# A change to a kernel

A Trainium2 kernel in raw Bass. Each change is traced through the code before it is run; then its result is given, and at the end why.

## The inputs

From the reference program:

~~~python
D_MODEL = 2048
BATCH = 1
SEQ = 256
DEPTH = 1
CHUNK = 64
QBLOCK = 128
EPS = 1e-6
MLA_HEADS = 8
MLA_NOPE = 128
MLA_ROPE = 64
MLA_V = 128
MLA_QK = MLA_NOPE + MLA_ROPE
Q_LORA = 512
KV_LORA = 256
ROPE_THETA = 10000.0
DSA_HEADS = 8
DSA_HD = 128
IDX_HEADS = 16
IDX_HD = 64
DSA_TOPK = 256
REL_BUCKETS = 32
REL_MAX_DIST = 128
PEER_HEADS = 8
PEER_NKEYS = 128
PEER_EXPERTS = PEER_NKEYS * PEER_NKEYS
PEER_DKEY = 256
PEER_TOPK = 16
MIX_WIDTH = MLA_HEADS * MLA_V + DSA_HEADS * DSA_HD
IN_SPLITS = (Q_LORA, KV_LORA, MLA_ROPE,
             DSA_HEADS * DSA_HD, DSA_HEADS * DSA_HD, DSA_HEADS * DSA_HD,
             IDX_HEADS * IDX_HD, IDX_HD, IDX_HEADS)
IN_WIDTH = sum(IN_SPLITS)
IN_OFFSETS = tuple(int(o) for o in np.cumsum(IN_SPLITS)[:-1])
kernel_name = "hybrid_mla_dsa_peer_block"
_drawn_inputs = setup_inputs
def setup_inputs(seed: int = 0) -> dict:
    key = jax.random.key(seed)
    ks = jax.random.split(key, 20)
    f32 = jnp.float32
    def nrm(k, shape, scale):
        return jax.random.normal(k, shape, f32) * scale
    def gain(k, shape):
        return 1.0 + 0.01 * jax.random.normal(k, shape, f32)
    return {
        "x": nrm(ks[0], (BATCH, SEQ, D_MODEL), 1.0),
        "g_attn": gain(ks[1], (DEPTH, D_MODEL)),
        "w_in": nrm(ks[2], (DEPTH, D_MODEL, IN_WIDTH), D_MODEL ** -0.5),
        "g_cq": gain(ks[3], (DEPTH, Q_LORA)),
        "g_ckv": gain(ks[4], (DEPTH, KV_LORA)),
        "w_uq": nrm(ks[5], (DEPTH, Q_LORA, MLA_HEADS * MLA_QK), Q_LORA ** -0.5),
        "w_ukv": nrm(ks[6], (DEPTH, KV_LORA, MLA_HEADS * (MLA_NOPE + MLA_V)), KV_LORA ** -0.5),
        "g_mla_q": gain(ks[7], (DEPTH, MLA_QK)),
        "g_mla_k": gain(ks[8], (DEPTH, MLA_QK)),
        "g_dsa_q": gain(ks[9], (DEPTH, DSA_HD)),
        "g_dsa_k": gain(ks[10], (DEPTH, DSA_HD)),
        "rel_bias": nrm(ks[11], (REL_BUCKETS, DSA_HEADS), 0.5),
        "w_o": nrm(ks[12], (DEPTH, MIX_WIDTH, D_MODEL), MIX_WIDTH ** -0.5),
        "g_ffn": gain(ks[13], (DEPTH, D_MODEL)),
        "w_pq": nrm(ks[14], (DEPTH, D_MODEL, PEER_HEADS * PEER_DKEY), D_MODEL ** -0.5),
        "sub_keys": nrm(ks[15], (DEPTH, PEER_HEADS, 2, PEER_NKEYS, PEER_DKEY // 2), (PEER_DKEY // 2) ** -0.5),
        "u_tab": nrm(ks[16], (DEPTH, PEER_EXPERTS, D_MODEL), D_MODEL ** -0.5),
        "v_tab": nrm(ks[17], (DEPTH, PEER_EXPERTS, D_MODEL), PEER_HEADS ** -0.5),
    }
def setup_inputs(seed=0):
    import zlib
    import numpy as np
    out = dict(_drawn_inputs(seed))
    spreads = {}
    factors = {'g_cq': 8.0,
     'g_ckv': 7.848,
     'g_mla_q': 8.0,
     'g_mla_k': 8.0,
     'g_dsa_q': 41.918,
     'g_dsa_k': 42.111,
     'g_ffn': 24.16,
     'rel_bias': 6.302}
    for name, (base, spread) in spreads.items():
        noise = np.random.default_rng([zlib.crc32(name.encode()), seed]).standard_normal(out[name].shape)
        drawn = base * np.exp(spread * noise) if base else spread * noise
        out[name] = __import__('jax').numpy.asarray(drawn.astype(out[name].dtype))
    for name, factor in factors.items():
        out[name] = (out[name] * factor).astype(out[name].dtype)
    return out
~~~

## The kernel

This version passes the check below. Parts that the changes do not touch are left out, as marked.

~~~python
import math
from contextlib import ExitStack
import concourse.bass as bass
import numpy as np
from concourse import mybir
def build_block(nc, io):
    F32 = mybir.dt.float32
    F32R = mybir.dt.float32r
    U32 = mybir.dt.uint32
    ALU = mybir.AluOpType
    ACT = mybir.ActivationFunctionType
    AX = mybir.AxisListType.X
    ds = bass.ds
    P = 128
    SEQ, D = io["x"].shape
    TT = SEQ // P
    KD = D // P
    IN_W = io["w_in"].shape[1]
    QL, CKV, ROPE = 512, 256, 64
    NH, NOPE, HD = 8, 128, 128
# ... lines 21 to 23 left out
    TOPK, NKEY = 16, 128
    EPS = 1e-6
    MASKED, REMOVED = -1.0e30, -3.0e38
# ... lines 27 to 29 left out
    O_VD = O_KD + NH * HD
    O_QI = O_VD + NH * HD
    O_KI = O_QI + IH * ID
# ... lines 33 to 39 stand in the diff
    B_IN = 0
    B_WO = B_IN + U_IN
    B_PQ = B_WO + U_WO
    B_U = B_PQ + U_PQ
    B_V = B_U + 2 * NKEY
    B_END = B_V + 2 * NKEY
    with ExitStack() as ctx:
        def sb(name, shape, dt=F32):
            return ctx.enter_context(nc.sbuf_tensor(name, shape, dt))
        def sem(name):
            return ctx.enter_context(nc.semaphore(name))
        acts = sb("acts", [P, NKEY * SEQ])
# ... lines 52 to 59 stand in the diff
        iota = sb("iota", [P, P])
        eps = sb("eps", [P, 1])
        gains = sb("gains", [P, 2 * KD + 10])
        slotT = sb("slotT", [P, 3, SEQ])
        early = sb("early", [P, 1536])
        stat = sb("stat", [P, 288])
        ps = ctx.enter_context(nc.psum_tensor("ps", [P, 8, 512], F32))
        G_ATTN, G_FFN, G_CQ, G_CKV, G_MQ, G_MK, G_DQ, G_DK = 0, KD, 2 * KD, 2 * KD + 4, 2 * KD + 6, 2 * KD + 7, 2 * KD + 8, 2 * KD + 9
        ckvT = early[:, 0:512].rearrange("p (k t) -> p k t", k=2)
        chunk_mask = early[:, 512:1024].rearrange("p (b s) -> p b s", b=TT)
        kpad = early[:, 1024:1280].rearrange("p (r d) -> p r d", r=2)
        rope_tab = early[:, 1280:1408].rearrange("p (f b c) -> p f b c", f=2, b=TT)
        rope_gain = early[:, 1408:1536].rearrange("p (f c) -> p f c", f=2)
# ... lines 73 to 78 stand in the diff
        A_WU = TT * IN_W
        w_uq = region(A_WU, 6144).rearrange("p (k n) -> p k n", k=4)
        w_ukv = region(A_WU + 6144, 4096).rearrange("p (k n) -> p k n", k=2)
        head_view = lambda at, n=8: region(at, n * SEQ).rearrange("p (h t) -> p h t", h=n)
# ... lines 83 to 101 left out
        probT = [proj[1][:, O_KD + 512 * i:O_KD + 512 * i + 512] for i in range(2)]
        bias_vec = region(A_WU, 512)
        xs = [region(D * b, D) for b in range(TT)]
# ... lines 105 to 123 stand in the diff
        ss_kr = stat[:, 12:14]
        ss_h = stat[:, 16:80].rearrange("p (b k h) -> p b k h", b=TT, k=4)
        rs_h = stat[:, 80:144].rearrange("p (b k h) -> p b k h", b=TT, k=4)
        j_max, j_nmax = stat[:, 144:176], stat[:, 176:208]
# ... lines 128 to 134 stand in the diff
        x_root, xn_done, xT_mm, hThi_done, hTlo_done = sem("x_root"), sem("xn_done"), sem("xT_mm"), sem("hThi_done"), sem("hTlo_done")
        proj_done = sem("proj_done")
        c_root, cn_done, cT_mm, cT_done, up_mm, up_done = sem("c_root"), sem("cn_done"), sem("cT_mm"), sem("cT_done"), sem("up_mm"), sem("up_done")
        sq_done, red_done, ss_done, h_root = sem("sq_done"), sem("red_done"), sem("ss_done"), sem("h_root")
        tok_ready, headT_mm, headT_done = sem("tok_ready"), sem("headT_mm"), sem("headT_done")
        dot_mm, relu_done, acc_done = sem("dot_mm"), sem("relu_done"), sem("acc_done")
# ... lines 141 to 147 stand in the diff
        JOBS = [(g, pr, b) for g in range(2) for pr in range(NH // 2) for b in range(TT)]
        kv_h = [kv[b].rearrange("p (h d) -> p h d", h=NH) for b in range(TT)]
        qm_h = [qm[b].rearrange("p (h d) -> p h d", h=NH) for b in range(TT)]
# ... lines 151 to 176 left out
        def width(n):
            return 512 if not isinstance(n, int) or n < N_IN - 1 else LAST_W
        @block.sync
# ... lines 180 to 186 stand in the diff
                sp.dma_start(dst, src).then_inc(raw_ready[j % NRAW], 16)
            sp.dma_start(acts[:, 0:TT * D].rearrange("p (b d) -> p b d", b=TT), io["x"].rearrange("(b p) d -> p b d", p=P)).then_inc(x_in, 16)
            sp.dma_start(ident[:, :], io["ident"]).then_inc(const_in, 16)
            sp.dma_start(eps[:, :], io["eps"]).then_inc(gain_in, 16)
            sp.dma_start(gains[:, :], io["gains"]).then_inc(gain_in, 16)
# ... lines 192 to 221 left out
        def _(pool):
# ... lines 223 to 229 left out
            pool.dma_start(io["bias_scratch"], acts[0:8, A_WU:A_WU + 512].unsqueeze(1).to_broadcast([8, P, 512])).then_inc(vec_out, 16)
            pool.wait_ge(vec_out, 16)
            for b in range(TT):
                first = SEQ - 1 - b * P
# ... lines 234 to 237 left out
            pool.wait_ge(ylo_done, len(JOBS))
            pool.dma_start(acts[:, 0:TT * D].rearrange("p (b d) -> p b d", b=TT), io["x"].rearrange("(b p) d -> p b d", p=P)).then_inc(x_back, 16)
            pool.dma_start(subk, io["sub_keys"]).then_inc(subk_in, 16)
# ... lines 241 to 247 stand in the diff
            links = [0]
            def link(*ins):
                for i in ins:
# ... lines 251 to 262 stand in the diff
            def norm_hi(first, gain):
                for k in range(KD):
                    act.wait_ge(xT_mm, first + k + 1)
                    nc.scalar.activation(hT_hi[:, k, :], ps[:, k % 8, 0:SEQ], ACT.Copy,
                                         scale=gains[:, gain + k:gain + k + 1]).then_inc(hThi_done, 1)
            act.wait_ge(x_in, 16)
            act.wait_ge(gain_in, 32)
# ... lines 270 to 282 stand in the diff
            in_block(1, 1)
            with act.Fori(1, N_IN // 2 - 1) as i:
                in_block(i * 2, 0)
                in_block(i * 2 + 1, 1)
            in_block(N_IN - 2, 0)
            in_block(N_IN - 1, 1)
            proj_out(N_IN - 1, 1)
            act.wait_ge(proj_done, N_IN)
# ... lines 291 to 323 left out
            for c in range(TT * IH // 2):
                S = P * (c // (IH // 2) + 1)
# ... lines 326 to 329 left out
            def exps(j):
                S = P * (JOBS[j][2] + 1)
                act.wait_ge(logit_done, j + 1)
                for hh in range(2):
                    part = logit[j % 2][:, hh * S:hh * S + S]
                    ins = nc.scalar.activation(part, part, ACT.Exp, bias=j_nmax[:, 2 * j + hh:2 * j + hh + 1],
                                               accum_out=j_sum[:, 2 * j + hh:2 * j + hh + 1])
                ins.then_inc(exp_done, 1)
            def probT_out(j):
                S = P * (JOBS[j][2] + 1)
# ... lines 340 to 362 left out
            def chunk_pair(i, base, out):
                for j in range(4):
                    split_hi(i * 4 + (base + j), j)
                    if j == 1 and not (isinstance(i, int) and i == 0):
                        out(i * 2 - 1, 1)
# ... lines 368 to 374 stand in the diff
                chunk_pair(i, B_PQ, queries_out)
            queries_out(15, 1)
            for g in range(8):
# ... lines 378 to 401 stand in the diff
            with act.Fori(1, NKEY // 2) as i:
                expert_pair(i)
        @block.vector
        def _(dve):
            links = [0]
            V = nc.vector
            def link(*ins):
                for i in ins:
# ... lines 410 to 418 stand in the diff
                for b in range(TT):
                    V.tensor_scalar(xn[b], xs[b], rs_x[:, b:b + 1], None, ALU.mult).then_inc(xn_done, 1)
            def norm_lo(nth, gain):
                for k in range(KD):
                    dve.wait_ge(hThi_done, nth * KD + k + 1)
                    V.scalar_tensor_tensor(hT_lo[:, k, :], ps[:, k % 8, 0:SEQ], gains[:, gain + k:gain + k + 1],
                                           hT_hi[:, k, :].bitcast(F32), ALU.mult, ALU.subtract).then_inc(hTlo_done, 1)
            link(V.memset(kpad, 0.0))
            dve.wait_ge(vec_mm, 1)
            V.tensor_copy(acts[0:8, A_WU:A_WU + 512], ps[0:8, 7, :]).then_inc(vec_ready, 1)
            norm_scale(0)
            norm_lo(0, G_ATTN)
            with dve.Fori(0, (N_IN - 1) * 2) as i:
# ... lines 432 to 438 stand in the diff
                V.tensor_scalar(proj[b][:, O_CQ:O_CQ + QL], proj[b][:, O_CQ:O_CQ + QL], rs_c[:, b:b + 1], None, ALU.mult).then_inc(cn_done, 1)
                V.tensor_scalar(proj[b][:, O_CKV:O_CKV + CKV], proj[b][:, O_CKV:O_CKV + CKV], rs_c[:, 2 + b:3 + b], None, ALU.mult).then_inc(cn_done, 1)
            for i, (src, bank, banks, b, kind) in enumerate(SQUARES):
# ... lines 442 to 444 left out
                V.tensor_reduce(ss_h[:, b, kind, :], sq, AX, ALU.add).then_inc(red_done, 1)
            dve.wait_ge(red_done, len(SQUARES))
            for b in range(TT):
                V.tensor_scalar(ss_h[:, b, 1, :], ss_h[:, b, 1, :], ss_kr[:, b:b + 1], None, ALU.add).then_inc(ss_done, 1)
# ... lines 449 to 454 left out
            for b in range(TT):
# ... lines 456 to 466 left out
                half = ROPE // 2
# ... lines 468 to 495 left out
            for c in range(TT * IH // 2):
                b, pr = c // (IH // 2), c % (IH // 2)
                S = P * (b + 1)
# ... lines 499 to 511 left out
            for b in range(TT):
                S = P * (b + 1)
# ... lines 514 to 520 left out
            def logits(j):
                g, pr, b = JOBS[j]
                S = P * (b + 1)
# ... lines 524 to 527 left out
                for hh in range(2):
                    h = 2 * pr + hh
                    add = bias[b][:, h, 0:S] if g else chunk_mask[:, b, 0:S]
# ... lines 531 to 534 left out
            def normalise(j):
                S = P * (JOBS[j][2] + 1)
                dve.wait_ge(exp_done, j + 1)
                link(V.reciprocal(j_rec[:, 2 * j:2 * j + 2], j_sum[:, 2 * j:2 * j + 2]))
                for hh in range(2):
                    part = logit[j % 2][:, hh * S:hh * S + S]
                    ins = V.tensor_scalar(part, part, j_rec[:, 2 * j + hh:2 * j + hh + 1], None, ALU.mult)
                ins.then_inc(prob_done, 1)
            def y_lo(j):
# ... lines 544 to 546 left out
                V.tensor_tensor(hT_lo[:, k:k + 2, b * P:b * P + P], ps[:, 4 + j % 2, 0:256].rearrange("p (h t) -> p h t", h=2),
                                hT_hi[:, k:k + 2, b * P:b * P + P].bitcast(F32), ALU.subtract).then_inc(ylo_done, 1)
            for step in range(len(JOBS) + 2):
                if step < len(JOBS):
                    logits(step)
                if 1 <= step <= len(JOBS):
                    normalise(step - 1)
# ... lines 554 to 560 stand in the diff
            for n in range(D // 512):
                for j in range(8):
                    split_lo(B_WO + 8 * n + j, j)
# ... lines 564 to 567 left out
            residual(D // 512 - 1)
            norm_scale(1)
            norm_lo(1, G_FFN)
# ... lines 571 to 624 stand in the diff
                    V.tensor_scalar(hot0[k], iota[:, :], slotT_flat[:, ds(g * 4 + k, 1)], slotT_flat[:, ds(g * 4 + (k + 2 * SEQ), 1)],
                                    ALU.is_equal, ALU.mult).then_inc(hot_done, 1)
            def gate(g, par):
# ... lines 628 to 645 stand in the diff
                        dve.wait_ge(ehi_done, i * 2 + (j // 2 + 1))
                        V.tensor_tensor(elo[j // 2][:, :], acts[:, ds(i * (2 * SEQ) + (j // 2) * SEQ, SEQ)], ehi[j // 2][:, :].bitcast(F32),
                                        ALU.subtract).then_inc(elo_done, 1)
                    split_lo(i * 4 + (B_V + j), j)
# ... lines 650 to 656 stand in the diff
        @block.tensor
        def _(pe):
            mm = nc.tensor.matmul
            pe.wait_ge(hot_in, 32)
            mm(ps[0:8, 7, :], acts[0:32, A_BIAS + 512:A_BIAS + 520], acts[0:32, A_BIAS:A_BIAS + 512], start=True, stop=True).then_inc(vec_mm, 1)
            def norm_transpose(nth):
                pe.wait_ge(xn_done, TT * nth + TT)
                for k in range(KD):
                    if k == 7 and nth == 0:
                        pe.wait_ge(vec_ready, 1)
                    if k >= 8:
                        pe.wait_ge(hTlo_done, nth * KD + k - 7)
                    for b in range(TT):
                        ins = nc.tensor.transpose(ps[:, k % 8, b * P:b * P + P], xn[b][:, k * P:k * P + P], ident[:, :])
                    ins.then_inc(xT_mm, 1)
# ... lines 672 to 689 stand in the diff
            with pe.Fori(1, N_IN // 2 - 1) as i:
                for par in range(2):
                    pe.wait_ge(proj_done, i * 2 + (par - 1))
                    tall_block(0, i * 2 + par, par, 512)
            for n in (N_IN - 2, N_IN - 1):
# ... lines 695 to 697 left out
            for k in range(6):
                off = O_CQ + P * k if k < 4 else O_CKV + P * (k - 4)
                for b in range(TT):
                    ins = nc.tensor.transpose(ps[:, k, b * P:b * P + P], proj[b][:, off:off + P], ident[:, :])
# ... lines 702 to 704 left out
            for g in range(14):
# ... lines 706 to 709 left out
                for k in range(ks):
                    ins = mm(ps[:, g % 8, :], src[:, k, b * P:b * P + P], w[:, k, :], start=k == 0, stop=k == ks - 1)
                ins.then_inc(up_mm, 1)
            pe.wait_ge(h_root, 4)
            for g, (srcs, dst, gain, need) in enumerate(GROUPS):
# ... lines 715 to 717 left out
                for i, src in enumerate(srcs):
                    ins = nc.tensor.transpose(ps[:, g % 8, i * P:i * P + P], src, ident[:, :])
                ins.then_inc(headT_mm, 1)
            pe.wait_ge(headT_done, len(GROUPS))
            for c in range(TT * IH // 2):
                b, pr = c // (IH // 2), c % (IH // 2)
                S = P * (b + 1)
                if c >= 2:
                    pe.wait_ge(relu_done, c - 1)
                for r in range(2):
                    ins = mm(ps[:, 6 + c % 2, r * S:r * S + S], qiT[:, pr, b * P:b * P + P], kiT[:, r, 0:S], start=True, stop=True)
                ins.then_inc(dot_mm, 1)
            def products(j):
                g, pr, b = JOBS[j]
                S = P * (b + 1)
# ... lines 733 to 735 left out
                for hh in range(2):
                    h = 2 * pr + hh
                    out = ps[:, j % 2, hh * S:hh * S + S]
                    if g == 0:
                        mm(out, qTn[:, h, t], kTn[:, h, 0:S], start=True, stop=False)
                        ins = mm(out, qTr[:, h, t], kTr[:, pr, 0:S], start=False, stop=True)
                    else:
                        ins = mm(out, qdT[:, h, t], kdT[:, h, 0:S], start=True, stop=True)
                ins.then_inc(logit_mm, 1)
            def prob_transpose(j):
# ... lines 746 to 749 left out
                for i in range(2 * (b + 1)):
                    ins = nc.tensor.transpose(ps[:, 2 + j % 2, i * P:i * P + P], logit[j % 2][:, i * P:i * P + P], ident[:, :])
                ins.then_inc(pT_mm, 1)
            def values(j):
# ... lines 754 to 757 left out
                for hh in range(2):
                    h = 2 * pr + hh
                    for s in range(b + 1):
                        v = proj[s][:, O_VD + h * HD:O_VD + h * HD + HD] if g else kv_h[s][:, h, NOPE:NOPE + HD]
                        i = hh * (b + 1) + s
                        ins = mm(ps[:, 4 + j % 2, hh * P:hh * P + P], v, probT[j % 2][:, i * P:i * P + P], start=s == 0, stop=s == b)
# ... lines 764 to 772 left out
            tall_block(B_WO, 0, 0, 512)
            tall_block(B_WO, 1, 1, 512)
            for n in (2, 3):
                pe.wait_ge(x2_done, TT * (n - 1))
# ... lines 777 to 797 stand in the diff
                wide_pair(i, B_PQ, qr_done)
            pe.wait_ge(qr_done, 16)
            pe.wait_ge(subk_in, 16)
            for g in range(8):
                b, q = g // 4, g % 4
                if g >= 4:
                    pe.wait_ge(score_done, g - 3)
                for i in range(4):
# ... lines 806 to 845 stand in the diff
            expert_pair(NKEY // 2 - 1, False, True)
    return nc
# ... lines 848 to 852 left out
def shape_constants(seq):
    half, chunk, tiles = 32, 64, seq // 128
# ... lines 855 to 862 left out
    made = {
        "ident": np.eye(128), "iota": np.tile(np.arange(128), (128, 1)), "eps": np.full((128, 1), 1e-6),
# ... lines 865 to 867 left out
def kernel(**inputs):
# ... lines 869 to 887 left out
    io = {n[3:]: nc.dram_tensor(n, v.shape, _mybir.dt.from_np(v.dtype), kind="ExternalInput").ap() for n, v in arrays.items()}
    io["out"] = nc.dram_tensor("out_0", (seq, d), f32, kind="ExternalOutput").ap()
    io["x2_scratch"] = nc.dram_tensor("x2_scratch", (seq, d), f32, kind="Internal").ap()
    io["bias_scratch"] = nc.dram_tensor("bias_scratch", (8, 128, 512), f32, kind="Internal").ap()
# ... lines 892 to 894 left out
~~~

## The check

Each version is built for the chip and then run in the instruction-level simulator with its race detector on. The run must end, and the outputs must be finite and agree with the reference within bounds. A version can fail by a data race, a semaphore race, a deadlock, NaN or inf, wrong values, a read of memory that it has not written, or a refusal by the build. The simulator fills memory that was never written with NaN and refuses most reads of bytes that still belong to an earlier tile.

## Change 1, to the kernel above

~~~diff
--- before.py
+++ after.py
@@ -33,7 +33,8 @@
     O_WI = O_KI + ID
     assert O_WI + IH == IN_W
     UNIT = 1024
-    NRAW, NPART = 4, 2
+    PIECE = UNIT // 2
+    NRAW, NPART = 4, 4
     N_IN = -(-IN_W // 512)
     LAST_W = IN_W - 512 * (N_IN - 1)
     U_IN, U_WO, U_PQ = 8 * N_IN, 8 * (D // 512), 2 * 16
@@ -52,8 +53,8 @@
         hT_hi = sb("hT_hi", [P, KD, SEQ], F32R)
         hT_lo = sb("hT_lo", [P, KD, SEQ], F32R)
         raw = [sb(f"raw{i}", [P, UNIT]) for i in range(NRAW)]
-        whi = [sb(f"w_hi{i}", [P, UNIT], F32R) for i in range(NPART)]
-        wlo = [sb(f"w_lo{i}", [P, UNIT], F32R) for i in range(NPART)]
+        whi = [sb(f"w_hi{i}", [P, PIECE], F32R) for i in range(NPART)]
+        wlo = [sb(f"w_lo{i}", [P, PIECE], F32R) for i in range(NPART)]
         ehi = [sb(f"e_hi{i}", [P, SEQ], F32R) for i in range(2)]
         elo = [sb(f"e_lo{i}", [P, SEQ], F32R) for i in range(2)]
         ident = sb("ident", [P, P])
@@ -73,6 +74,7 @@
         krot = early[:, 0:512]
         hot1 = [early[:, 128 * i:128 * i + 128] for i in range(4)]
         hot0 = [early[:, 512 + 128 * i:512 + 128 * i + 128] for i in range(4)]
+        gelu_buf = [early[:, 1024 + SEQ * i:1024 + SEQ * i + SEQ] for i in range(2)]
         def region(at, n):
             return acts[:, at:at + n]
         proj = [region(b * IN_W, IN_W) for b in range(TT)]
@@ -105,19 +107,18 @@
         xn = [region(TT * D + D * b, D) for b in range(TT)]
         qr = region(2 * TT * D, 16 * SEQ).rearrange("p (c t) -> p c t", c=16)
         subk = region(2 * TT * D + 16 * SEQ, 16 * NKEY).rearrange("p (c n) -> p c n", c=16)
-        A_TK = 20480
-        cand = region(A_TK, 2048)
-        pick = region(A_TK + 2048, 2048)
-        top_v = region(A_TK + 4096, 256).rearrange("p (c j) -> p c j", c=16)
-        top_iu = region(A_TK + 4352, 256).bitcast(U32).rearrange("p (c j) -> p c j", c=16)
-        top_i = region(A_TK + 4608, 256).rearrange("p (c j) -> p c j", c=16)
-        c_v = region(A_TK + 4864, 128).rearrange("p (h j) -> p h j", h=NH)
-        c_iu = region(A_TK + 4992, 128).bitcast(U32).rearrange("p (h j) -> p h j", h=NH)
-        c_digit_u = region(A_TK + 5120, 256).bitcast(U32).rearrange("p (f h j) -> p f h j", f=2, h=NH)
-        c_digit = region(A_TK + 5376, 256).rearrange("p (f h j) -> p f h j", f=2, h=NH)
-        slot = region(A_TK + 5632, 384).rearrange("p (f s) -> p f s", f=3)
-        gate_sum = region(A_TK + 6016, 16)
-        score = [region(A_TK + 8192 + 2048 * b, 2048).rearrange("p (c n) -> p c n", c=16) for b in range(TT)]
+        A_SCORE = NKEY * SEQ - TT * 2048
+        A_TK = A_SCORE - 2560
+        score = [region(A_SCORE + 2048 * b, 2048).rearrange("p (c n) -> p c n", c=16) for b in range(TT)]
+        A_SLOT = A_TK
+        slot = region(A_SLOT, 3 * SEQ).rearrange("p (f s) -> p f s", f=3)
+        h_score = region(A_TK + 768, 256).rearrange("p (f n) -> p f n", f=2)
+        cand = region(A_TK + 1024, 256)
+        pick = region(A_TK + 1280, 512).rearrange("p (f k j) -> p f k j", f=2, k=TOPK)
+        pair16 = lambda at: region(A_TK + 1792 + at, 32).rearrange("p (f j) -> p f j", f=2)
+        top_v, top_iu, top_i, c_digit_u, c_digit = pair16(0), pair16(32).bitcast(U32), pair16(64), pair16(96).bitcast(U32), pair16(128)
+        c_v, c_iu = region(A_TK + 1952, 16), region(A_TK + 1968, 16).bitcast(U32)
+        gate_sum = region(A_TK + 1984, 32).rearrange("p (f j) -> p f j", f=2)
         acts_e = acts[:, :].rearrange("p (e t) -> p e t", t=SEQ)
         ss_x, rs_x = stat[:, 0:2], stat[:, 2:4]
         ss_c, rs_c = stat[:, 4:8], stat[:, 8:12]
@@ -128,7 +129,7 @@
         j_sum, j_rec = stat[:, 208:240], stat[:, 240:272]
         top8 = stat[:, 272:280]
         raw_ready = [sem(f"raw_ready{i}") for i in range(NRAW)]
-        hi_done, lo_done, unit_used = sem("hi_done"), sem("lo_done"), sem("unit_used")
+        hi_done, lo_done, piece_used = sem("hi_done"), sem("lo_done"), sem("piece_used")
         x_in, const_in, gain_in, mask_in, wu_in = sem("x_in"), sem("const_in"), sem("gain_in"), sem("mask_in"), sem("wu_in")
         hot_in, vec_mm, vec_ready, vec_out, bias_in = sem("hot_in"), sem("vec_mm"), sem("vec_ready"), sem("vec_out"), sem("bias_in")
         x_back, subk_in, x2_done, x2_stored, x2_back = sem("x_back"), sem("subk_in"), sem("x2_done"), sem("x2_stored"), sem("x2_back")
@@ -141,7 +142,8 @@
         logit_mm, logit_done, exp_done, prob_done = sem("logit_mm"), sem("logit_done"), sem("exp_done"), sem("prob_done")
         pT_mm, pT_done, y_mm, yhi_done, ylo_done = sem("pT_mm"), sem("pT_done"), sem("y_mm"), sem("yhi_done"), sem("ylo_done")
         qr_done, score_mm, score_done = sem("qr_done"), sem("score_mm"), sem("score_done")
-        cmax_done, cexp_done, slot_done, slotT_mm, slotT_done = sem("cmax_done"), sem("cexp_done"), sem("slot_done"), sem("slotT_mm"), sem("slotT_done")
+        head_step, slot_ready, cexp_done, slot_done = sem("head_step"), sem("slot_ready"), sem("cexp_done"), sem("slot_done")
+        slotT_mm, slotT_done, ones_set, applied = sem("slotT_mm"), sem("slotT_done"), sem("ones_set"), sem("applied")
         gelu_done, hot_done, gate_mm, gated = sem("gelu_done"), sem("hot_done"), sem("gate_mm"), sem("gated")
         ehi_done, elo_done, out_ready, out_sent = sem("ehi_done"), sem("elo_done"), sem("out_ready"), sem("out_sent")
         dve_chain, act_chain = sem("dve_chain"), sem("act_chain")
@@ -180,7 +182,7 @@
         def _(sp):
             def load(u, j, src):
                 if not (isinstance(u, int) and u < NRAW):
-                    sp.wait_ge(lo_done, u - (NRAW - 1))
+                    sp.wait_ge(lo_done, u * 2 - 2 * (NRAW - 1))
                 dst = raw[j % NRAW][:, 0:src.free_size()]
                 if len(src.shape) == 3:
                     dst = dst.rearrange("p (k n) -> p k n", k=src.shape[1])
@@ -241,7 +243,14 @@
             pool.wait_ge(x2_done, 8)
             pool.dma_start(io["x2_scratch"].rearrange("(b p) d -> p b d", p=P), acts[:, 0:TT * D].rearrange("p (b d) -> p b d", b=TT)).then_inc(x2_stored, 16)
             pool.wait_ge(x2_stored, 16)
-            pool.wait_ge(unit_used, B_V + 4 * TT * D // SEQ)
+            half = NKEY * SEQ // 2
+            pool.memset(region(half, A_TK - half), 1.0).then_inc(ones_set, 1)
+            pool.wait_ge(slot_ready, NH)
+            pool.memset(region(A_SCORE, 2048), 1.0).then_inc(ones_set, 1)
+            pool.wait_ge(slotT_mm, TT)
+            pool.memset(region(A_TK, 2560), 1.0)
+            pool.memset(region(A_SCORE + 2048, 2048), 1.0).then_inc(ones_set, 1)
+            pool.wait_ge(piece_used, 2 * B_V + 4 * (TT * D // SEQ))
             pool.dma_start(acts[:, 0:TT * D].rearrange("p (b d) -> p b d", b=TT), io["x2_scratch"].rearrange("(b p) d -> p b d", p=P)).then_inc(x2_back, 16)
         @block.scalar
         def _(act):
@@ -251,12 +260,12 @@
                     i.then_inc(act_chain, 1)
                 links[0] += len(ins)
                 act.wait_ge(act_chain, links[0])
-            def split_hi(u, j, w=UNIT):
-                fill = u // NRAW if isinstance(u, int) else None
+            def split_hi(u, j, w=PIECE):
                 act.wait_ge(raw_ready[j % NRAW], (u - j % NRAW) * (16 // NRAW) + 16)
-                if not (isinstance(u, int) and u < NPART):
-                    act.wait_ge(unit_used, u - (NPART - 1))
-                nc.scalar.activation(whi[j % NPART][:, 0:w], raw[j % NRAW][:, 0:w], ACT.Copy).then_inc(hi_done, 1)
+                for half in range(2):
+                    if not (isinstance(u, int) and 2 * u + half < NPART):
+                        act.wait_ge(piece_used, u * 2 + (half + 1 - NPART))
+                    nc.scalar.activation(whi[(2 * j + half) % NPART][:, 0:w], raw[j % NRAW][:, half * w:half * w + w], ACT.Copy).then_inc(hi_done, 1)
             def norm_root():
                 link(*[nc.scalar.activation(xn[b], xs[b], ACT.Square, accum_out=ss_x[:, b:b + 1]) for b in range(TT)])
                 nc.scalar.activation(rs_x, ss_x, ACT.Sqrt, bias=eps[:, :], scale=1.0 / D).then_inc(x_root, 1)
@@ -270,13 +279,13 @@
             norm_root()
             norm_hi(0, G_ATTN)
             def proj_out(n, par):
-                act.wait_ge(unit_used, n * 8 + 8)
+                act.wait_ge(piece_used, n * 16 + 16)
                 for b in range(TT):
                     ins = nc.scalar.activation(acts[:, ds(n * 512 + b * IN_W, width(n))], ps[:, 2 * par + b, 0:width(n)], ACT.Copy)
                 ins.then_inc(proj_done, 1)
             def in_block(n, par):
                 for j in range(8):
-                    split_hi(n * 8 + j, j, 2 * width(n))
+                    split_hi(n * 8 + j, j, width(n))
                     if j == 1 and not (isinstance(n, int) and n == 0):
                         proj_out(n - 1, 1 - par)
             in_block(0, 0)
@@ -368,7 +377,7 @@
                     if j == 3:
                         out(i * 2, 0)
             def queries_out(c, par):
-                act.wait_ge(unit_used, c * 2 + (B_PQ + 2))
+                act.wait_ge(piece_used, c * 4 + (2 * B_PQ + 4))
                 nc.scalar.activation(acts[:, ds(c * SEQ + 2 * TT * D, SEQ)], ps[:, par, 0:SEQ], ACT.Copy).then_inc(qr_done, 1)
             chunk_pair(0, B_PQ, queries_out)
             with act.Fori(1, U_PQ // 4) as i:
@@ -378,24 +387,42 @@
                 b, q = g // 4, g % 4
                 act.wait_ge(score_mm, g + 1)
                 nc.scalar.activation(score[b][:, 4 * q:4 * q + 4, :], ps[:, 2 + g % 4, :].rearrange("p (c n) -> p c n", c=4), ACT.Copy).then_inc(score_done, 1)
-            for b in range(TT):
-                act.wait_ge(cmax_done, b + 1)
-                nc.scalar.activation(slot[:, 2, :], slot[:, 2, :], ACT.Exp).then_inc(cexp_done, 1)
             act.wait_ge(x2_stored, 16)
-            act.wait_ge(slotT_mm, TT)
             def gelu(c, par):
-                act.wait_ge(unit_used, c * 2 + (B_U + 2))
+                act.wait_ge(piece_used, c * 4 + (2 * B_U + 4))
                 nc.scalar.activation(acts[:, ds(c * SEQ, SEQ)], ps[:, par, 0:SEQ], ACT.Gelu).then_inc(gelu_done, 1)
             chunk_pair(0, B_U, gelu)
-            with act.Fori(1, NKEY // 2) as i:
+            with act.Fori(1, NKEY // 4) as i:
                 chunk_pair(i, B_U, gelu)
-            gelu(NKEY - 1, 1)
+            gelu(NKEY // 2 - 1, 1)
+            act.wait_ge(slot_ready, 2 * NH)
+            nc.scalar.activation(slot[:, 2, :], slot[:, 2, :], ACT.Exp).then_inc(cexp_done, 1)
+            def gelu_beside(c, par):
+                act.wait_ge(piece_used, c * 4 + (2 * B_U + 4))
+                act.wait_ge(applied, c - (NKEY // 2 + 1))
+                nc.scalar.activation(gelu_buf[par], ps[:, par, 0:SEQ], ACT.Gelu).then_inc(gelu_done, 1)
+            def second_half(i, first):
+                for j in range(4):
+                    split_hi(i * 4 + (B_U + j), j)
+                    if j == 1 and not first:
+                        gelu_beside(i * 2 - 1, 1)
+                    if j == 3:
+                        if first:
+                            act.wait_ge(piece_used, 2 * NKEY + 2 * B_U + 4)
+                            nc.scalar.activation(gelu_buf[0], ps[:, 0, 0:SEQ], ACT.Gelu).then_inc(gelu_done, 1)
+                        else:
+                            gelu_beside(i * 2, 0)
+            second_half(NKEY // 4, True)
+            with act.Fori(NKEY // 4 + 1, NKEY // 2) as i:
+                second_half(i, False)
+            gelu_beside(NKEY - 1, 1)
             act.wait_ge(gated, SEQ // 4)
+            act.wait_ge(applied, NKEY // 2)
             def expert_pair(i):
                 for j in range(4):
                     if j % 2 == 0:
                         if not (isinstance(i, int) and i == 0):
-                            act.wait_ge(unit_used, i * 4 + (B_V + j - 2))
+                            act.wait_ge(piece_used, i * 8 + (2 * B_V + 2 * j - 4))
                         nc.scalar.activation(ehi[j // 2][:, :], acts[:, ds(i * (2 * SEQ) + (j // 2) * SEQ, SEQ)], ACT.Copy).then_inc(ehi_done, 1)
                     split_hi(i * 4 + (B_V + j), j)
             expert_pair(0)
@@ -410,9 +437,12 @@
                     i.then_inc(dve_chain, 1)
                 links[0] += len(ins)
                 dve.wait_ge(dve_chain, links[0])
-            def split_lo(u, j, w=UNIT):
-                dve.wait_ge(hi_done, u + 1)
-                V.tensor_tensor(wlo[j % NPART][:, 0:w], raw[j % NRAW][:, 0:w], whi[j % NPART][:, 0:w].bitcast(F32), ALU.subtract).then_inc(lo_done, 1)
+            def split_lo(u, j, w=PIECE):
+                for half in range(2):
+                    dve.wait_ge(hi_done, u * 2 + (half + 1))
+                    slot_no = (2 * j + half) % NPART
+                    V.tensor_tensor(wlo[slot_no][:, 0:w], raw[j % NRAW][:, half * w:half * w + w], whi[slot_no][:, 0:w].bitcast(F32),
+                                    ALU.subtract).then_inc(lo_done, 1)
             def norm_scale(nth):
                 dve.wait_ge(x_root, nth + 1)
                 link(V.reciprocal(rs_x, rs_x))
@@ -432,7 +462,7 @@
                 for j in range(4):
                     split_lo(i * 4 + j, j)
             for j in range(8):
-                split_lo(8 * (N_IN - 1) + j, j, 2 * LAST_W)
+                split_lo(8 * (N_IN - 1) + j, j, LAST_W)
             dve.wait_ge(c_root, 2)
             link(V.reciprocal(rs_c, rs_c))
             for b in range(TT):
@@ -554,7 +584,7 @@
                 if step >= 2:
                     y_lo(step - 2)
             def residual(n):
-                dve.wait_ge(unit_used, B_WO + 8 * n + 8)
+                dve.wait_ge(piece_used, 2 * B_WO + 16 * n + 16)
                 for b in range(TT):
                     cols = xs[b][:, n * 512:n * 512 + 512]
                     V.tensor_tensor(cols, ps[:, 2 * (n % 2) + b, :], cols, ALU.add).then_inc(x2_done, 1)
@@ -571,54 +601,62 @@
             with dve.Fori(0, U_PQ // 4) as i:
                 for j in range(4):
                     split_lo(i * 4 + (B_PQ + j), j)
-            for b in range(TT):
-                for g in range(4):
-                    dve.wait_ge(score_done, 4 * b + g + 1)
-                sc = score[b]
-                link(*[V.max(top_v[:, c, 0:8], sc[:, c, :]) for c in range(16)])
-                link(*[V.max_index(top_iu[:, c, 0:8], top_v[:, c, 0:8], sc[:, c, :]) for c in range(16)])
-                link(*[V.match_replace(sc[:, c, :], top_v[:, c, 0:8], sc[:, c, :], REMOVED) for c in range(16)])
-                link(*[V.max(top_v[:, c, 8:16], sc[:, c, :]) for c in range(16)])
-                link(*[V.max_index(top_iu[:, c, 8:16], top_v[:, c, 8:16], sc[:, c, :]) for c in range(16)])
-                halves = top_v.rearrange("p (h f) j -> p h f j", f=2)
-                link(V.tensor_copy(top_i, top_iu),
-                     V.tensor_tensor(cand.rearrange("p (h i j) -> p h i j", h=NH, i=TOPK),
-                                     halves[:, :, 0, :].unsqueeze(3).to_broadcast([P, NH, TOPK, TOPK]),
-                                     halves[:, :, 1, :].unsqueeze(2).to_broadcast([P, NH, TOPK, TOPK]), ALU.add))
-                pairs = [cand[:, 256 * h:256 * h + 256] for h in range(NH)]
-                link(*[V.max(c_v[:, h, 0:8], pairs[h]) for h in range(NH)])
-                link(*[V.max_index(c_iu[:, h, 0:8], c_v[:, h, 0:8], pairs[h]) for h in range(NH)])
-                link(*[V.match_replace(pairs[h], c_v[:, h, 0:8], pairs[h], REMOVED) for h in range(NH)])
-                link(*[V.max(c_v[:, h, 8:16], pairs[h]) for h in range(NH)])
-                link(*[V.max_index(c_iu[:, h, 8:16], c_v[:, h, 8:16], pairs[h]) for h in range(NH)])
-                if b:
-                    dve.wait_ge(slotT_mm, b)
-                link(V.tensor_scalar(c_digit_u[:, 0], c_iu, 4, None, ALU.logical_shift_right),
-                     V.tensor_scalar(c_digit_u[:, 1], c_iu, 15, None, ALU.bitwise_and))
-                link(V.tensor_copy(c_digit, c_digit_u))
-                V.tensor_tensor(slot[:, 2, :].rearrange("p (h j) -> p h j", h=NH), c_v, c_v[:, :, 0:1].to_broadcast([P, NH, TOPK]), ALU.subtract).then_inc(cmax_done, 1)
-                pick4 = pick.rearrange("p (h k j) -> p h k j", h=NH, k=TOPK)
-                keys = top_i.rearrange("p (h f) j -> p h f j", f=2)
+            dve.wait_ge(score_done, 8)
+            steps = 15
+            with dve.Fori(0, TT * NH) as i:
+                count = [0]
+                def step(*ins):
+                    ins[-1].then_inc(head_step, 1)
+                    count[0] += 1
+                    dve.wait_ge(head_step, i * steps + count[0])
+                def split(j):
+                    split_lo(i * 8 + (B_U + j), j)
+                halves = [h_score[:, f, :] for f in range(2)]
+                split(0)
+                step(V.tensor_copy(h_score, acts[:, ds(i * 256 + A_SCORE, 256)].rearrange("p (f n) -> p f n", f=2)))
+                step(*[V.max(top_v[:, f, 0:8], halves[f]) for f in range(2)])
+                split(1)
+                step(*[V.max_index(top_iu[:, f, 0:8], top_v[:, f, 0:8], halves[f]) for f in range(2)],
+                     *[V.match_replace(halves[f], top_v[:, f, 0:8], halves[f], REMOVED) for f in range(2)])
+                step(*[V.max(top_v[:, f, 8:16], halves[f]) for f in range(2)])
+                split(2)
+                step(*[V.max_index(top_iu[:, f, 8:16], top_v[:, f, 8:16], halves[f]) for f in range(2)])
+                step(V.tensor_copy(top_i, top_iu),
+                     V.tensor_tensor(cand.rearrange("p (i j) -> p i j", i=TOPK), top_v[:, 0, :].unsqueeze(2).to_broadcast([P, TOPK, TOPK]),
+                                     top_v[:, 1, :].unsqueeze(1).to_broadcast([P, TOPK, TOPK]), ALU.add))
+                split(3)
+                step(V.max(c_v[:, 0:8], cand))
+                step(V.max_index(c_iu[:, 0:8], c_v[:, 0:8], cand), V.match_replace(cand, c_v[:, 0:8], cand, REMOVED))
+                split(4)
+                step(V.max(c_v[:, 8:16], cand))
+                step(V.max_index(c_iu[:, 8:16], c_v[:, 8:16], cand))
+                split(5)
+                step(V.tensor_scalar(c_digit_u[:, 0, :], c_iu, 4, None, ALU.logical_shift_right),
+                     V.tensor_scalar(c_digit_u[:, 1, :], c_iu, 15, None, ALU.bitwise_and))
+                step(V.tensor_copy(c_digit, c_digit_u))
+                split(6)
+                step(V.tensor_tensor(pick, c_digit.unsqueeze(3).to_broadcast([P, 2, TOPK, TOPK]),
+                                     iota[:, 0:TOPK].unsqueeze(1).unsqueeze(1).to_broadcast([P, 2, TOPK, TOPK]), ALU.is_equal))
+                step(V.tensor_tensor(pick, pick, top_i.unsqueeze(2).to_broadcast([P, 2, TOPK, TOPK]), ALU.mult))
+                split(7)
                 for f in range(2):
-                    link(V.tensor_tensor(pick4, c_digit[:, f].unsqueeze(3).to_broadcast([P, NH, TOPK, TOPK]),
-                                         iota[:, 0:TOPK].unsqueeze(1).unsqueeze(1).to_broadcast([P, NH, TOPK, TOPK]), ALU.is_equal))
-                    link(V.tensor_tensor(pick4, pick4, keys[:, :, f, :].unsqueeze(2).to_broadcast([P, NH, TOPK, TOPK]), ALU.mult))
-                    link(V.tensor_reduce(slot[:, f, :], pick.rearrange("p (s j) -> p s j", j=TOPK), AX, ALU.add))
-                dve.wait_ge(cexp_done, b + 1)
-                gates = slot[:, 2, :].rearrange("p (h j) -> p h j", h=NH)
-                link(V.tensor_reduce(gate_sum[:, 0:NH], gates, AX, ALU.add))
-                link(V.reciprocal(gate_sum[:, NH:2 * NH], gate_sum[:, 0:NH]))
-                V.tensor_tensor(gates, gates, gate_sum[:, NH:2 * NH].unsqueeze(2).to_broadcast([P, NH, TOPK]), ALU.mult).then_inc(slot_done, 1)
+                    V.tensor_reduce(acts[:, ds(i * TOPK + (A_SLOT + f * SEQ), TOPK)], pick[:, f], AX, ALU.add)
+                V.tensor_scalar(acts[:, ds(i * TOPK + (A_SLOT + 2 * SEQ), TOPK)], c_v, c_v[:, 0:1], None, ALU.subtract).then_inc(slot_ready, 1)
+                step(V.tensor_copy(top8, c_v[:, 0:8]))
+                assert count[0] == steps
+            dve.wait_ge(cexp_done, 1)
+            gates = slot[:, 2, :].rearrange("p (h j) -> p h j", j=TOPK)
+            link(V.tensor_reduce(gate_sum[:, 0, :], gates, AX, ALU.add))
+            link(V.reciprocal(gate_sum[:, 1, :], gate_sum[:, 0, :]))
+            V.tensor_tensor(gates, gates, gate_sum[:, 1, :].unsqueeze(2).to_broadcast([P, TT * NH, TOPK]), ALU.mult).then_inc(slot_done, 1)
             for b in range(TT):
                 dve.wait_ge(slotT_mm, b + 1)
                 V.tensor_copy(slotT[:, :, b * P:b * P + P], ps[:, 6 + b, 0:384].rearrange("p (f t) -> p f t", f=3)).then_inc(slotT_done, 1)
             dve.wait_ge(slotT_done, TT)
-            with dve.Fori(0, NKEY // 2) as i:
-                for j in range(4):
-                    split_lo(i * 4 + (B_U + j), j)
+            dve.wait_ge(ones_set, 3)
+            slotT_flat = slotT[:, :, :].rearrange("p f t -> p (f t)")
             def hots(g):
                 for k in range(4):
-                    t = g * 4 + k
                     if not (isinstance(g, int) and g == 0):
                         dve.wait_ge(gate_mm, g * 4 + (k - 3))
                     V.tensor_scalar(hot1[k], iota[:, :], slotT_flat[:, ds(g * 4 + (k + SEQ), 1)], None, ALU.is_equal)
@@ -628,18 +666,34 @@
                 dve.wait_ge(gate_mm, g * 4 + 4)
                 a = acts_e[:, :, ds(g * 4, 4)].rearrange("p e t -> p t e")
                 V.tensor_tensor(a, a, ps[:, 2 + par, :].rearrange("p (t e) -> p t e", t=4), ALU.mult).then_inc(gated, 1)
-            slotT_flat = slotT[:, :, :].rearrange("p f t -> p (f t)")
-            dve.wait_ge(gelu_done, NKEY)
-            hots(0)
-            hots(1)
-            gate(0, 0)
-            with dve.Fori(1, SEQ // 8) as i:
-                hots(i * 2)
-                gate(i * 2 - 1, 1)
-                hots(i * 2 + 1)
-                gate(i * 2, 0)
+            def apply(c, par, g, groups):
+                dve.wait_ge(gelu_done, c + 1)
+                dve.wait_ge(gated, groups)
+                col = acts[:, ds(c * SEQ, SEQ)]
+                V.tensor_tensor(col, col, gelu_buf[par], ALU.mult).then_inc(applied, 1)
+            def second_half(i, first):
+                g = i * 2 - NKEY // 2
+                split_lo(i * 4 + B_U, 0)
+                hots(g)
+                split_lo(i * 4 + (B_U + 1), 1)
+                if not first:
+                    gate(g - 1, 1)
+                    apply(i * 2 - 1, 1, g, g)
+                split_lo(i * 4 + (B_U + 2), 2)
+                hots(g + 1)
+                split_lo(i * 4 + (B_U + 3), 3)
+                if not first:
+                    dve.wait_ge(applied, g)
+                gate(g, 0)
+                apply(i * 2, 0, g, g + 1)
+            dve.wait_ge(gelu_done, NKEY // 2)
+            second_half(NKEY // 4, True)
+            with dve.Fori(NKEY // 4 + 1, NKEY // 2) as i:
+                second_half(i, False)
             gate(SEQ // 4 - 1, 1)
+            apply(NKEY - 1, 1, None, SEQ // 4)
             dve.wait_ge(gated, SEQ // 4)
+            dve.wait_ge(applied, NKEY // 2)
             def expert_pair(i):
                 for j in range(4):
                     if j % 2 == 0:
@@ -650,7 +704,7 @@
             with dve.Fori(0, NKEY // 2) as i:
                 expert_pair(i)
             dve.wait_ge(x2_back, 16)
-            dve.wait_ge(unit_used, B_END)
+            dve.wait_ge(piece_used, 2 * B_END)
             for g in range(8):
                 b, n = g // 4, g % 4
                 V.tensor_tensor(xn[b][:, n * 512:n * 512 + 512], ps[:, g, :], xs[b][:, n * 512:n * 512 + 512], ALU.add).then_inc(out_ready, 1)
@@ -672,18 +726,15 @@
             pe.wait_ge(const_in, 16)
             norm_transpose(0)
             def tall_block(base, n, par, w):
-                for j in range(8):
-                    pe.wait_ge(lo_done, n * 8 + (base + j + 1))
-                    for kk in range(2):
-                        k = 2 * j + kk
-                        rows = slice(kk * w, kk * w + w)
-                        for b in range(TT):
-                            out = ps[:, 2 * par + b, 0:w]
-                            t = slice(b * P, b * P + P)
-                            mm(out, hT_hi[:, k, t], whi[j % NPART][:, rows], start=k == 0, stop=False)
-                            mm(out, hT_hi[:, k, t], wlo[j % NPART][:, rows], start=False, stop=False)
-                            ins = mm(out, hT_lo[:, k, t], whi[j % NPART][:, rows], start=False, stop=k == KD - 1)
-                    ins.then_inc(unit_used, 1)
+                for k in range(KD):
+                    pe.wait_ge(lo_done, n * 16 + (2 * base + k + 1))
+                    for b in range(TT):
+                        out = ps[:, 2 * par + b, 0:w]
+                        t = slice(b * P, b * P + P)
+                        mm(out, hT_hi[:, k, t], whi[k % NPART][:, 0:w], start=k == 0, stop=False)
+                        mm(out, hT_hi[:, k, t], wlo[k % NPART][:, 0:w], start=False, stop=False)
+                        ins = mm(out, hT_lo[:, k, t], whi[k % NPART][:, 0:w], start=False, stop=k == KD - 1)
+                    ins.then_inc(piece_used, 1)
             pe.wait_ge(hTlo_done, KD)
             tall_block(0, 0, 0, 512)
             tall_block(0, 1, 1, 512)
@@ -777,21 +828,22 @@
                 tall_block(B_WO, n, n % 2, 512)
             pe.wait_ge(x2_done, 8)
             norm_transpose(1)
+            def wide_piece(i, base, j, c):
+                pe.wait_ge(lo_done, i * 8 + (2 * base + j + 1))
+                for kk in range(4):
+                    k = 4 * (j % 4) + kk
+                    w = slice(kk * P, kk * P + P)
+                    out = ps[:, c, 0:SEQ]
+                    mm(out, whi[j % NPART][:, w], hT_hi[:, k, :], start=k == 0, stop=False)
+                    mm(out, whi[j % NPART][:, w], hT_lo[:, k, :], start=False, stop=False)
+                    ins = mm(out, wlo[j % NPART][:, w], hT_hi[:, k, :], start=False, stop=k == KD - 1)
+                ins.then_inc(piece_used, 1)
             def wide_pair(i, base, out_done):
                 for c in range(2):
                     if not (isinstance(i, int) and i == 0):
                         pe.wait_ge(out_done, i * 2 + (c - 1))
-                    for half in range(2):
-                        j = 2 * c + half
-                        pe.wait_ge(lo_done, i * 4 + (base + j + 1))
-                        for kk in range(8):
-                            k = 8 * half + kk
-                            w = slice(kk * P, kk * P + P)
-                            out = ps[:, c, 0:SEQ]
-                            mm(out, whi[half][:, w], hT_hi[:, k, :], start=k == 0, stop=False)
-                            mm(out, whi[half][:, w], hT_lo[:, k, :], start=False, stop=False)
-                            ins = mm(out, wlo[half][:, w], hT_hi[:, k, :], start=False, stop=k == KD - 1)
-                        ins.then_inc(unit_used, 1)
+                    for j in range(4):
+                        wide_piece(i, base, 4 * c + j, c)
             pe.wait_ge(hTlo_done, 2 * KD)
             wide_pair(0, B_PQ, qr_done)
             with pe.Fori(1, U_PQ // 4) as i:
@@ -806,40 +858,44 @@
                     c = 4 * q + i
                     ins = mm(ps[:, 2 + g % 4, i * P:i * P + P], qr[:, c, b * P:b * P + P], subk[:, c, :], start=True, stop=True)
                 ins.then_inc(score_mm, 1)
+            wide_pair(0, B_U, gelu_done)
+            with pe.Fori(1, NKEY // 4) as i:
+                wide_pair(i, B_U, gelu_done)
+            pe.wait_ge(slot_done, 1)
             for b in range(TT):
-                pe.wait_ge(slot_done, b + 1)
                 for f in range(3):
-                    ins = nc.tensor.transpose(ps[:, 6 + b, f * P:f * P + P], slot[:, f, :], ident[:, :])
+                    ins = nc.tensor.transpose(ps[:, 6 + b, f * P:f * P + P], slot[:, f, b * P:b * P + P], ident[:, :])
                 ins.then_inc(slotT_mm, 1)
-            wide_pair(0, B_U, gelu_done)
-            with pe.Fori(1, NKEY // 2) as i:
-                wide_pair(i, B_U, gelu_done)
-            def gate_pair(i):
-                for q in range(2):
-                    if not (isinstance(i, int) and i == 0):
-                        pe.wait_ge(gated, i * 2 + (q - 1))
-                    for k in range(4):
-                        pe.wait_ge(hot_done, i * 8 + (4 * q + k + 1))
-                        mm(ps[:, 2 + q, k * P:k * P + P], hot1[k], hot0[k], start=True, stop=True).then_inc(gate_mm, 1)
-            gate_pair(0)
-            with pe.Fori(1, SEQ // 8) as i:
-                gate_pair(i)
+            def gate_group(g, q, first):
+                if not first:
+                    pe.wait_ge(gated, g - 1)
+                for k in range(4):
+                    pe.wait_ge(hot_done, g * 4 + (k + 1))
+                    mm(ps[:, 2 + q, k * P:k * P + P], hot1[k], hot0[k], start=True, stop=True).then_inc(gate_mm, 1)
+            def second_half(i, first):
+                for c in range(2):
+                    pe.wait_ge(gelu_done, i * 2 + (c - 1))
+                    for j in range(4):
+                        wide_piece(i, B_U, 4 * c + j, c)
+                        if j == 2:
+                            gate_group(i * 2 + (c - NKEY // 2), c, first)
+            second_half(NKEY // 4, True)
+            with pe.Fori(NKEY // 4 + 1, NKEY // 2) as i:
+                second_half(i, False)
+            pe.wait_ge(gated, SEQ // 4)
             def expert_pair(i, first, last):
                 for c in range(2):
                     pe.wait_ge(elo_done, i * 2 + (c + 1))
-                    for half in range(2):
-                        pe.wait_ge(lo_done, i * 4 + (B_V + 2 * c + half + 1))
+                    for q in range(4):
+                        pe.wait_ge(lo_done, i * 8 + (2 * B_V + 4 * c + q + 1))
                         start, stop = first and c == 0, last and c == 1
                         for b in range(TT):
                             t = slice(b * P, b * P + P)
-                            for q in range(2):
-                                out, cols = ps[:, 4 * b + 2 * half + q, :], slice(512 * q, 512 * q + 512)
-                                mm(out, ehi[c][:, t], whi[half][:, cols], start=start, stop=False)
-                                mm(out, ehi[c][:, t], wlo[half][:, cols], start=False, stop=False)
-                            for q in range(2):
-                                out, cols = ps[:, 4 * b + 2 * half + q, :], slice(512 * q, 512 * q + 512)
-                                ins = mm(out, elo[c][:, t], whi[half][:, cols], start=False, stop=stop)
-                        ins.then_inc(unit_used, 1)
+                            out = ps[:, 4 * b + q, :]
+                            mm(out, ehi[c][:, t], whi[q][:, :], start=start, stop=False)
+                            mm(out, ehi[c][:, t], wlo[q][:, :], start=False, stop=False)
+                            ins = mm(out, elo[c][:, t], whi[q][:, :], start=False, stop=stop)
+                        ins.then_inc(piece_used, 1)
             expert_pair(0, True, False)
             with pe.Fori(1, NKEY // 2 - 1) as i:
                 expert_pair(i, False, False)
~~~

### Trace

1. The diff, hunk by hunk.
   - Constants: `PIECE`=512, `NPART`=4; `whi`/`wlo` become four 512-wide slots (same bytes).
   - `gelu_buf`: `early` 1024:1536.
   - `acts` map: `A_SCORE`=28672, `A_TK`=26112, `slot` widened to 3×256, per-head scratch.
   - Semaphores: `piece_used`, `head_step`, `slot_ready`, `ones_set`, `applied`; `cmax_done` goes.
   - SP: `load` wait in pieces. Pool: memsets to 1.0, and the x2 reload wait.
   - ACT: `split_hi` per piece, output waits, single `Exp`, `gelu_beside` into `gelu_buf`.
   - DVE: `split_lo` per piece, top-k as a 16-trip `Fori` mixed with splits, `apply`, `second_half`.
   - PE: `tall_block`, `wide_piece`, `gate_group`, `second_half`, `expert_pair` per piece.

2. Pieces. IN_W=5008, so N_IN=10, LAST_W=400, B_WO=80, B_PQ=112, B_U=144, B_V=400, B_END=656. Piece p=2u+half goes to slot p%4; all bases are multiples of 4, so `(2 * j + half) % NPART` agrees. Rewriting the slot needs p-4 used, a count of p-3: `u * 2 + (half + 1 - NPART)` gives that. Raw reuse for unit u needs unit u-4, lo count 2u-6, which `u * 2 - 2 * (NRAW - 1)` equals. The last block reads raw 0:400 and 400:800, the layout written with 2×400. These close.

3. PE consumers. `tall_block` waits n*16+2*base+k+1 and reads slot k%4. `wide_piece` waits i*8+2*base+j+1, with k=4*(j%4)+kk. V pieces q=0..3 go to banks 4b+q, the banks used before. `ehi` reuse: j=0 waits 8i-4 relative to 2*B_V, the end of chunk 2i-2; j=2 waits 8i. Both match.

4. Can the first half of U overwrite live data? Gelu fills 0:16384. x2 occupies 0:4096 and is guarded by `x2_stored`; `xn`, `qr` and `subk` end by 14336, and PE finishes the score matmuls before its U pieces. `score` and scratch start at 26112. No overlap.

5. Head loop. The `step` calls number 15, equal to `steps`, so trip i starts at 15i and trip 15 ends at 240. Head i reads A_SCORE+256i; heads 8..15 fall in score[1]. There are 8 splits per trip, 128 units, which is 64 chunks. Each read of a result follows a `step` wait. `max_index` stands before `match_replace` on the FIFO DVE queue, with no wait between them. Slot column i*16+j matches `slot[:, f, b*P:...]`, since i=8b+h.

6. Is `slot` ordered across engines? ACT waits `slot_ready` 16, DVE waits `cexp_done`, and PE waits `slot_done` after the normalising multiply. Banks 6 and 7 are read by DVE before its second half. Ordered.

7. Pool. The first memset covers 16384:26112. The score[0] memset waits `slot_ready` 8, after heads 0..7 copied their scores. The last two wait `slotT_mm` 2, after DVE scratch use and the transposes. DVE waits `ones_set` 3 before touching these columns. GpSimd writes only SBUF here. Closed.

8. Second-half PSUM and `gelu_buf`. Group g uses bank 2+g%2 and waits gated g-1, so group g-2 was read. `gelu_beside(c)` waits applied c-65; local chunk c-66 applied gives exactly c-65. Chunk 65 waits 0, chunk 66 waits 1. PE's wait on `gelu_done` i*2+c-1 frees bank c.

9. Deadlock? In trip i, `apply(2i-1)` needs gelu 2i-1, which ACT issues after its j=1 split; DVE has already made splits 0 and 1. `hots(g+1)` needs gate_mm 4g+4, and PE reaches that after piece 8i+2, whose lo part is done. `gate(g,0)` then meets its wait, and `apply(2i)` follows split 3. No cycle appears.

10. Now the DVE's own accesses to `acts`. `apply` writes `col = acts[:, ds(c * SEQ, SEQ)]`, all 256 tokens of chunk c. `gate` reads and writes `acts_e[:, :, ds(g * 4, 4)]`, all 128 chunks for four tokens. Every gate/apply pair with c≥64 overlaps. `apply` after `gate` is guarded by `dve.wait_ge(gated, groups)`: in trip i, counts g and g+1 cover every earlier gate.

11. Is `gate` after `apply` guarded? `gate` itself waits only `gate_mm`. Trip 33 has g=2. Just before `gate(2,0)` stands `dve.wait_ge(applied, g)`, count 2, covering chunks 64 and 65. But `gate(1,1)` comes earlier in that trip, after trip 32's `apply(64, ...)`. It needs applied 1, and nothing waits for it. Between them stand four split subtractions and eight hots, with waits on `hi_done` and `gate_mm`.

12. Might those waits imply the apply? `gate_mm` 8 comes from hots(1), issued in trip 32 before `apply(64)`. The split of piece 8i+3 needs ACT's slot release, piece_used 8i, whose lo increments were also issued before that apply. ACT's latest gelu ahead of that split, chunk 2i-2=64, uses the constant branch in trip 32 and waits for no `applied`; in later trips its wait is 2i-67 against a needed 2i-65. So no chain reaches it.

13. The tail is sharper. Trip 63 ends with `apply(126, 0, 62, 63)`, raising applied to 63. Directly after the loop stands `gate(SEQ // 4 - 1, 1)`. Its only wait, gate_mm 256, comes from hots(63), issued before split 3, gate(62) and that apply. Gate 63 reads chunk 126, tokens 252..255, the last elements that `apply` has just written. The waits for `applied` 64 come after it. No other DVE instruction intervenes.

14. Does queue order close it? The Trainium skill's VectorE page says the drain after a DVE op does not make a same-engine read-after-write safe: without a semaphore, the tail of the previous op's output is read stale. The unguarded pair is exactly that form, on the output's tail. It does say one intervening DVE op removes the staleness seen in its measurements, which may soften step 11's pair on the chip, but not the tail pair.

15. Weighing. Slot arithmetic, memory map and semaphore counts close, and no deadlock appears. The remaining fault is an `acts` read-after-write on DVE with no ordering semaphore: first at `gate(1,1)` after `apply(64)`, and adjacent at `gate(63,1)` after `apply(126)`. Since the missing order does not depend on schedule, the forecast is a reported data race; stale values would be its consequence. The doubt left is how strictly the detector treats in-order DVE accesses.

Verdict before the run: it fails with a data race (chance of passing: 25 in 100).

### Result

The version failed with a data race.

~~~text
RaceCondition: Single-core race (core 0)
READ(acts) without proper synchronization with prior op WRITE(acts) which is DVE instruction #1314, but this READ is only synchronized with DVE instructions through #1313.
Prior Instruction I-2989 : DVE TensorTensor wait:S[gated]>=1 out=[dt.float32@acts_set+16384:[[32768, 128], [1, 256]]] in=[dt.float32@acts_set+16384:[[32768, 128], [1, 256]], dt.float32@early_set+1024:[[1536, 128], [1, 256]]] op=AluOpType.mult  update:S[applied]++1
Current Instruction I-3122 : DVE TensorTensor out=[dt.float32@acts_set:R[DVE_tmp_3125][[32768, 128], [1, 4], [256, 128]]] in=[dt.float32@acts_set:R[DVE_tmp_3125][[32768, 128], [1, 4], [256, 128]], dt.float32@ps_set+1536:[[4096, 128], [1, 512]]] op=AluOpType.mult  update:S[gated]++1
~~~

## Trying a fix

Steps 11 and 13 found this fault. The prior write, offset 16384 = 64*256 with `gated` >= 1, is `apply(64)`; the current read, PSUM offset 1536 (bank 3), is `gate(1, 1)`. Each parity-1 gate, the tail one included, needs a wait for all earlier applies.

~~~diff
--- before.py
+++ after.py
@@ -678,4 +678,5 @@
                 split_lo(i * 4 + (B_U + 1), 1)
                 if not first:
+                    dve.wait_ge(applied, g - 1)
                     gate(g - 1, 1)
                     apply(i * 2 - 1, 1, g, g)
@@ -691,4 +692,5 @@
             with dve.Fori(NKEY // 4 + 1, NKEY // 2) as i:
                 second_half(i, False)
+            dve.wait_ge(applied, NKEY // 2 - 1)
             gate(SEQ // 4 - 1, 1)
             apply(NKEY - 1, 1, None, SEQ // 4)
~~~

Before trip i's first gate, 1 + 2*(i - 33) = 2i - 65 = g - 1 applies have been issued; after trip 63 there are 63. The waits count exactly those, all earlier on the same queue, so neither race nor new deadlock should remain. The existing wait for g covers the even gate. The risk is a fault hidden later, in the second half's buffers or in the expert stage, whose counts close when recounted; a pass is likely. Chance of passing: 85 in 100.

The patched version passed the check.

The pass confirms that the detector accepts both waits and that the check finds no other fault in the second half or the expert stage; the patched version was not run on a chip. The patch cures the fault: each wait holds its gate until the earlier applies have completed. No run tested either hunk alone. The whole change is kept.

## Why change 1 failed

The rule comes from the message and the Trainium skill's VectorE page: a read-after-write between two DVE instructions, with no explicit drain between them, needs a semaphore. Before the change no `apply` existed, and the gates touched disjoint tokens after `dve.wait_ge(gelu_done, NKEY)`. Harm on a chip is unclear: twelve DVE ops stand between the reported pair, where one removed the measured staleness, and the adjacent tail pair reaches chunk 126 only at the 127th element.

The trace in hindsight. Step 11 decided it: `gate(1,1)` "needs applied 1, and nothing waits for it". Step 12's search for a chain of waits also holds on recount.

Step 14 is false where it says the tail pair "is exactly that form, on the output's tail". In the measured case the reader starts on the tail. Here `rearrange("p e t -> p t e")` makes chunk 126 the 127th element read for each token.

The closing doubt, how strictly the detector treats DVE accesses in queue order, is settled for a read after a write: it reports one that neither a semaphore nor an explicit drain orders. The second place named, `gate(SEQ // 4 - 1, 1)` after `apply(126)`, is guarded in the patched version by the wait for 63; no run tested that place alone. The patched version's pass also bears out step 9's finding of no deadlock.

To carry over. When a new DVE update is interleaved with an existing DVE op over the same tensor, in the same slicing or another, check both directions, and for each read that crosses the other's writes find an explicit drain between them or a wait, direct or through a chain, that cannot pass until the last such write or a later DVE compute instruction has completed, in the first trip and after the loop as well.
